# A change to a kernel

A Trainium2 kernel in Tile. Each change is traced through the code before it is run; then its result is given, and at the end why.

## The inputs

From the reference program:

~~~python
D_MODEL = 1024
BATCH = 1
SEQ = 512
DEPTH = 1
CHUNK = 64
N_META = 16
Q_BLOCK = 128
EPS = 1e-6
GLA_HEADS = 4
GLA_DK = 64
GLA_DV = 128
GLA_GATE_RANK = 16
GLA_TAU = 16.0
GLA_QK = GLA_HEADS * GLA_DK
GLA_VW = GLA_HEADS * GLA_DV
MLA_HEADS = 4
MLA_Q_RANK = 256
MLA_KV_RANK = 128
MLA_NOPE = 128
MLA_ROPE = 64
MLA_V = 128
MLA_OUT = MLA_HEADS * MLA_V
ROPE_BASE = 10000.0
D_MIX = GLA_VW + MLA_OUT
IN_WIDTHS = (GLA_QK, GLA_QK, GLA_VW, GLA_VW, GLA_GATE_RANK, MLA_Q_RANK, MLA_KV_RANK, MLA_ROPE)
D_IN = sum(IN_WIDTHS)
N_GROUPS = 8
EXPERTS_PER_GROUP = 8
N_EXPERTS = N_GROUPS * EXPERTS_PER_GROUP
TOP_K = 2
D_EXPERT = 512
MOE_BLOCK = 128
HG_HEADS = 8
HG_DK = 64
HG_DV = 64
HG_WIDTH = HG_HEADS * HG_DK
CONV_WIDTH = 512
CONV_K = 3
N_BRANCH = 2
PEER_HEADS = 8
PEER_NKEYS = 128
PEER_N = PEER_NKEYS * PEER_NKEYS
PEER_QDIM = 256
PEER_HALF = PEER_QDIM // 2
PEER_TOPK = 16
PEER_BLOCK = 128
IN_SPLITS = [HG_WIDTH] * 4 + [CONV_WIDTH] * 3 + [N_BRANCH * D_MODEL]
def setup_inputs(seed=0):
    out = dict(first_inputs(seed))
    for name, value in second_inputs(seed + 1).items():
        if name != "x":
            out[name + "_2"] = value
    return out
def setup_inputs(seed=0):
    import zlib
    import numpy as np
    out = dict(_drawn_inputs(seed))
    spreads = {}
    factors = {'mla_q_norm': 4.65,
     'mla_kv_norm': 3.791,
     'router_group_b': 11.61,
     'router_expert_b': 12.656,
     'hg_lb_logits_2': 4.142,
     'hg_out_norm_g_2': 12.171,
     'norm_final_g_2': 23.859,
     'gla_b_a': 3.236,
     'gla_out_norm': 6.238,
     'ffn_norm': 3.574,
     'norm_ffn_g_2': 10.805}
    for name, (base, spread) in spreads.items():
        noise = np.random.default_rng([zlib.crc32(name.encode()), seed]).standard_normal(out[name].shape)
        drawn = base * np.exp(spread * noise) if base else spread * noise
        out[name] = __import__('jax').numpy.asarray(drawn.astype(out[name].dtype))
    for name, factor in factors.items():
        out[name] = (out[name] * factor).astype(out[name].dtype)
    return out
~~~

## The kernel

This version passes the check below. Parts that the changes do not touch are left out, as marked.

~~~python
import math
from contextlib import ExitStack
from itertools import chain
import numpy as np
import concourse.bass as bass
import concourse.tile as tile
from concourse import mybir
from concourse._compat import with_exitstack
FT = mybir.dt.float32
FR = mybir.dt.float32r
BF = mybir.dt.bfloat16
F16 = mybir.dt.float16
I32 = mybir.dt.int32
U32 = mybir.dt.uint32
I8 = mybir.dt.int8
AF = mybir.ActivationFunctionType
OP = mybir.AluOpType
AX = mybir.AxisListType
PS = bass.MemoryType.PSUM
D = 1024
T = 512
NM = 16
L = T + NM
HL = L // 2
EPS = 1e-6
RING = 4
NEG = -1.0e30
_VECS = [("mix_norm", 8), ("gla_b_a", 2), ("gla_out_norm", 4), ("mla_q_norm", 2), ("mla_kv_norm", 1),
# ... lines 29 to 31 left out
VOFF = {}
# ... lines 33 to 36 left out
NV = _o
CONSTS = ["ident", "ones", "chunk_causal", "before", "blk4", "ones64"]
class K:
    pass
def _dbg(k, name, ap):
    if k.dbg is not None and name in k.dbg:
        k.nc.sync.dma_start(k.dbg[name], ap)
def split(k, pool, src, shape, tag, bufs, tags=None):
    nc = k.nc
    th, tl = tags or (tag + "h", tag + "l")
    hi = pool.tile(shape, FR, name=tag + "h", tag=th, bufs=bufs)
    lo = pool.tile(shape, FR, name=tag + "l", tag=tl, bufs=bufs)
    nc.scalar.activation(hi, src, AF.Copy)
    nc.vector.tensor_tensor(lo, src, hi.bitcast(FT), op=OP.subtract)
    return hi, lo
def mm3(k, outs, wh, wl, xh, xl, first=True, last=True):
    nc = k.nc
    kc = wh.shape[1]
    for c in range(kc):
        for n, (w, x) in enumerate(((wh, xh), (wh, xl), (wl, xh))):
            for o, s in outs:
                nc.tensor.matmul(o, w[:, c, :], x[:, c, s], start=first and c == 0 and n == 0,
                                 stop=last and c == kc - 1 and n == 2)
def phase_a(k):
# ... lines 61 to 64 left out
    with ExitStack() as ctx:
        sb = ctx.enter_context(tc.tile_pool(name="a_sb", bufs=1, reuse_waits="tile"))
        wk = ctx.enter_context(tc.tile_pool(name="a_wk", bufs=2, reuse_waits="tile"))
        pools = ctx.enter_context(ExitStack())
        ps = pools.enter_context(tc.tile_pool(name="a_ps", bufs=2, reuse_waits="tile", space=PS))
        def pm(n=1, parts=128):
            if n == 1:
                t = ps.tile([128, 512], FT, name="mm", tag="mm", bufs=4)
            else:
                t = ps.tile([128, 2, 512], FT, name="uu", tag="uu", bufs=2)
            return t
        gain = lambda n, c: k.vecs[:, VOFF[n] + c:VOFF[n] + c + 1]
        xg = [sb.tile([128, 8, L], FR, name=f"xg{i}", tag="big", bufs=2) for i in range(2)]
        xh, xl = xg
        rstd = sb.tile([128, L], FT, name="rstd")
        pss = pm(2)
        rope = sb.tile([128, 2, L], FT, name="rope")
        wa2 = sb.tile([80, 256], FT, name="wa2")
        nc.scalar.dma_start(wa2[64:80], I["w_a2"])
        rmask = sb.tile([128, L], FT, name="rmask")
# ... lines 85 to 87 left out
        mrow = sb.tile([1, 128], BF, name="mrow")
        nc.gpsimd.memset(mrow[:, 0:64], 1.0)
        nc.gpsimd.memset(mrow[:, 64:128], 0.0)
        nrow = sb.tile([1, 64], BF, name="nrow")
        nc.gpsimd.memset(nrow, NEG)
        for c in range(8):
# ... lines 94 to 97 left out
            sq = wk.tile([128, L], FT, name="sq", tag="t528", bufs=5)
# ... lines 99 to 102 left out
        sq = wk.tile([128, L], FT, name="sums", tag="t528", bufs=5)
# ... lines 104 to 109 left out
        rcol = sb.tile([128, 5], FT, name="rcol")
# ... lines 111 to 115 left out
        def wunit(w, c0, M, kc=8):
            return split(k, wk, w[:, :, c0:c0 + M], [128, kc, M], f"w{kc}", 2)
        def evac(dst, p, s=None):
            if s is None:
                nc.vector.tensor_tensor(dst.rearrange("p (a b) -> p a b", a=2), p[:dst.shape[0], :, :HL],
                                        r2[:dst.shape[0]], op=OP.mult)
            else:
                nc.vector.tensor_tensor(dst, p, rstd[:, s], op=OP.mult)
        def unit528(w, c0, M, dst):
            wh, wl = wunit(w, c0, M)
            p = pm(2)
            mm3(k, [(p[:M, i, :HL], s) for i, s in enumerate(halves)], wh, wl, xh, xl)
            evac(dst, p)
        def unit512(w, c0, dst):
            wh, wl = wunit(w, c0, 128)
            p = pm()
            mm3(k, [(p, X0)], wh, wl, xh, xl)
            evac(dst, p, X0)
        w = k.load(I["w_in0"], [128, 8, 208])
        nc.sync.dma_start(rope, I["rope"])
        X = sb.tile([80, L], FT, name="X")
        unit528(w, 128, 80, X)
        kv = sb.tile([128, L], FT, name="kv", tag="s2")
        unit528(w, 0, 128, kv)
        w = k.load(I["w_ink"], [128, 8, 256])
        kq = sb.tile([128, 4, L], FT, name="kq", tag="s10")
# ... lines 142 to 146 left out
        b = sb.tile([128, 2, L], FT, name="b", tag="s4")
        for c in range(2):
# ... lines 149 to 152 left out
            xa = wk.tile([128, L], FT, name="xa", tag="t528", bufs=5)
            e = wk.tile([128, L], FT, name="e", tag="t528", bufs=5)
            la = wk.tile([128, L], FT, name="la", tag="t528", bufs=5)
# ... lines 156 to 163 left out
        qz = sb.tile([128, 2, T], FT, name="qz")
# ... lines 165 to 170 left out
        dec = sb.tile([128, 2, 8], FT, name="dec")
        ke = sb.tile([128, 2, T], FT, name="ke")
        k2 = sb.tile([128, 2, L], FT, name="k2")
        for c in range(2):
            last = bx(c)[:, :, 63:64]
            nc.scalar.activation(dec[:, c], bx(c)[:, :, 63], AF.Exp, scale=1.0 / 16)
            eb = wk.tile([128, T], FT, name="eb", tag="t528", bufs=5)
            en = wk.tile([128, T], FT, name="en", tag="t528", bufs=5)
            el = wk.tile([128, L], FT, name="el", tag="t528", bufs=5)
# ... lines 180 to 187 left out
            nc.vector.tensor_tensor(ke[:, c], kz[:, c, X0], en, op=OP.mult)
            nc.vector.tensor_tensor(k2[:, c], kz[:, c], el, op=OP.mult)
        wv = [k.load(I["w_inv"][i], [128, 4, 512]) for i in range(2)]
        vz = sb.tile([128, 5, 512], FT, name="vz", tag="vz")
        pv = [pm() for _ in range(4)] + [pm(2)[:, 0]]
        for c in range(8):
            if c % 2 == 0:
                wh, wl = split(k, wk, wv[c // 4][:, c % 4:c % 4 + 2, :], [128, 2, 512], "w8", 2)
            for j in range(5):
                t0 = NM + 128 * j if j < 4 else 0
                for n, (x, w) in enumerate(((xh, wh), (xh, wl), (xl, wh))):
                    nc.tensor.matmul(pv[j], x[:, c, t0:t0 + 128], w[:, c % 2, :], start=c == 0 and n == 0,
                                     stop=c == 7 and n == 2)
        for j in range(5):
            pr = 128 if j < 4 else NM
            nc.scalar.activation(vz[:pr, j], pv[j][:pr], AF.Copy, scale=rcol[:pr, j:j + 1])
        def latent(z, n, cols, norm):
            kc = len(z)
            p = pm(2)
            sl = halves if cols == L else (slice(0, T),)
            for c in range(kc):
                sq = wk.tile([128, L], FT, name="sq2", tag="t528", bufs=5)
                nc.scalar.activation(sq[:, :cols], z[c], AF.Square)
                for i, s in enumerate(sl):
                    nc.tensor.matmul(p[:, i, :s.stop - s.start], k.ones, sq[:, s], start=c == 0, stop=c == kc - 1)
            rs = wk.tile([128, L], FT, name="rs", tag="t528", bufs=5)
            if cols == L:
                nc.scalar.activation(rs.rearrange("p (a b) -> p a b", a=2), p[:, :, :HL], AF.Sqrt,
                                     scale=1.0 / n, bias=k.eps)
            else:
                nc.scalar.activation(rs[:, :cols], p[:, 0], AF.Sqrt, scale=1.0 / n, bias=k.eps)
            nc.vector.reciprocal(rs[:, :cols], rs[:, :cols])
            hl = sb.tile([128, 2, kc, cols], FR, name=norm, tag="s5" if kc == 1 else "s8")
            hi, lo = hl[:, 0], hl[:, 1]
            for c in range(kc):
                y = wk.tile([128, L], FT, name="y", tag="t528", bufs=5)[:, :cols]
                nc.vector.scalar_tensor_tensor(y, z[c], gain(norm, c), rs[:, :cols], op0=OP.mult, op1=OP.mult)
                nc.scalar.activation(hi[:, c], y, AF.Copy)
                nc.vector.tensor_tensor(lo[:, c], y, hi[:, c].bitcast(FT), op=OP.subtract)
            return hi, lo
        kvh, kvl = latent([kv], 128, L, "mla_kv_norm")
        qlh, qll = latent([ql[:, 0], ql[:, 1]], 256, T, "mla_q_norm")
        _dbg(k, "qlh", qlh.bitcast(FT))
        _dbg(k, "qll", qll.bitcast(FT))
        k2t = sb.tile([128, 5, 256], FT, name="k2t")
        for j in range(5):
            t0, n = (NM + 128 * j, 128) if j < 4 else (0, NM)
            p = pm()
            for c in range(2):
                nc.tensor.transpose(p[:n, 128 * c:128 * c + 128], k2[:, c, t0:t0 + n], k.ident)
            nc.vector.tensor_copy(k2t[:n, j], p[:n, 0:256])
        S = sb.tile([128, 2, 8, 128], FT, name="S")
        p0 = pm()
        for c in range(2):
            pz = [pm(), pm()]
            at = lambda i: p0[:, 128 * c:128 * c + 128] if i == 0 else pz[(i - 1) % 2][:, (i - 1) // 2 * 128:][:, :128]
            for i in (0, 1, 3, 5, 7, 2, 4, 6):
                r0, r1, j = (0, NM, 4) if i == 0 else (64 * ((i - 1) % 2), 64 * ((i - 1) % 2) + 64, (i - 1) // 2)
                for a in range(2):
                    h = 2 * c + a
                    nc.tensor.matmul(at(i)[64 * a:64 * a + 64], k2t[r0:r1, j, 64 * h:64 * h + 64],
                                     vz[r0:r1, j, 128 * h:128 * h + 128], start=True, stop=True)
            nc.vector.tensor_copy(S[:, c, 0], at(0))
            for i in range(1, 8):
                nc.vector.scalar_tensor_tensor(S[:, c, i], S[:, c, i - 1], dec[:, c, i - 1:i], at(i),
                                               op0=OP.mult, op1=OP.add)
        sr = sb.tile([128, 4, T], FT, name="sr")
        for i in range(2):
            w = k.load(I["w_inr"][i], [128, 8, 256])
            for c in range(2):
                unit512(w, 128 * c, sr[:, 2 * i + c])
                nc.scalar.activation(sr[:, 2 * i + c], sr[:, 2 * i + c], AF.Silu)
        wkv = k.load(I["w_kvb"], [128, 1, 1024])
        wqb = k.load(I["w_qb"], [128, 2, 1024])
        qkn = sb.tile([128, 8, L], FT, name="qkn", tag="big", bufs=2)
        kn, qn = qkn[:, 0:4], qkn[:, 4:8, :T]
        vm = sb.tile([128, 5, 512], FT, name="vm", tag="s10")
        wh, wl = split(k, wk, wkv[:, :, 512:], [128, 1, 512], "w8", 2)
        for j in range(5):
            t0 = NM + 128 * j if j < 4 else 0
            p = pm()
            for n, (x, y) in enumerate(((kvh, wh), (kvh, wl), (kvl, wh))):
                nc.tensor.matmul(p, x[:, 0, t0:t0 + 128], y[:, 0], start=n == 0, stop=n == 2)
            pr = 128 if j < 4 else NM
            nc.scalar.activation(vm[:pr, j], p[:pr], AF.Copy)
        qr = sb.tile([128, 2, T], FT, name="qr", tag="s4")
        def query(u):
            wh, wl = split(k, wk, wqb[:, :, 128 * u:128 * u + 128], [128, 2, 128], "w8", 2)
            p = pm()
            mm3(k, [(p, slice(0, T))], wh, wl, qlh, qll)
            return p
        def mla_in(h):
            wh, wl = split(k, wk, wkv[:, :, 128 * h:128 * h + 128], [128, 1, 128], "w8", 2)
            p = pm(2)
            mm3(k, [(p[:, i, :HL], s) for i, s in enumerate(halves)], wh, wl, kvh, kvl)
            nc.scalar.activation(kn[:, h].rearrange("p (a b) -> p a b", a=2), p[:, :, :HL], AF.Copy)
            nc.vector.tensor_copy(qn[:, h], query(h))
            if h % 2 == 0:
                c = h // 2
                nc.vector.tensor_tensor(qr[:, c], query(4 + c), rope[:, 0, X0], op=OP.mult)
                t = wk.tile([128, T], FT, name="t", tag="t528", bufs=5)
                nc.vector.tensor_tensor(t, query(6 + c), rope[:, 1, X0], op=OP.mult)
                nc.vector.tensor_tensor(qr[:, c], qr[:, c], t, op=OP.add)
        mla_in(0)
        kr = sb.tile([128, L], FT, name="kr", tag="s2")
        t = wk.tile([128, L], FT, name="ts", tag="t528", bufs=5)
        nc.vector.tensor_copy(t[0:32], X[32:64])
        nc.vector.tensor_copy(t[32:64], X[0:32])
        nc.vector.tensor_tensor(kr[0:64], X[0:64], rope[0:64, 0], op=OP.mult)
        nc.vector.tensor_tensor(t[0:64], t[0:64], rope[0:64, 1], op=OP.mult)
        nc.vector.tensor_tensor(kr[0:64], kr[0:64], t[0:64], op=OP.add)
        nc.vector.tensor_copy(kr[64:128], kr[0:64])
        gy = sb.tile([128, 2, 4, T], FR, name="gy", tag="big", bufs=2)
        def gla(h):
            c, a = h // 2, h % 2
            rows = slice(64 * a, 64 * a + 64)
            p = pm()
            for j in range(4):
                s = slice(128 * j, 128 * j + 128)
                nc.tensor.matmul(p[:, s], ke[rows, c, s], qz[rows, c, s], start=True, stop=True)
            att = wk.tile([128, 4, 128], FT, name="att", tag="t528", bufs=5)
            nc.vector.tensor_tensor(att, p.rearrange("p (a b) -> p a b", a=4),
                                    k.cmask[:, None, :].to_broadcast([128, 4, 128]), op=OP.mult)
            po = pm()
            for j in range(4):
                nc.tensor.matmul(po[:, 128 * j:128 * j + 128], vz[:, j, 128 * h:128 * h + 128], att[:, j],
                                 start=True, stop=False, skip_group_check=True)
                for i in range(2):
                    s = slice(128 * j + 64 * i, 128 * j + 64 * i + 64)
                    nc.tensor.matmul(po[:, s], S[rows, c, 2 * j + i], qz[rows, c, s], start=False, stop=True,
                                     skip_group_check=True)
            sq = wk.tile([128, T], FT, name="sqo", tag="t528", bufs=5)
            nc.scalar.activation(sq, po, AF.Square)
            p2 = pm()
            nc.tensor.matmul(p2, k.ones, sq, start=True, stop=True)
            rs = wk.tile([128, T], FT, name="rso", tag="t528", bufs=5)
            nc.scalar.activation(rs, p2, AF.Sqrt, scale=1.0 / 128, bias=k.eps)
            nc.vector.reciprocal(rs, rs)
            y = wk.tile([128, T], FT, name="yo", tag="t528", bufs=5)
            nc.vector.tensor_tensor(y, po, rs, op=OP.mult)
            nc.vector.scalar_tensor_tensor(y, y, gain("gla_out_norm", h), sr[:, h], op0=OP.mult, op1=OP.mult)
            nc.scalar.activation(gy[:, 0, h], y, AF.Copy)
            nc.vector.tensor_tensor(gy[:, 1, h], y, gy[:, 0, h].bitcast(FT), op=OP.subtract)
        scale = 192.0 ** -0.5
        def mla_scores(h, j):
            a, c = h % 2, h // 2
            rows = slice(64 * a, 64 * a + 64)
            N = NM + 128 * (j + 1)
            q = slice(128 * j, 128 * j + 128)
            p = pm(2)
            parts = [(0, 0, N)] if N <= 512 else [(0, 0, HL), (1, HL, L)]
            for n, (i, a0, a1) in enumerate(parts):
                nc.tensor.matmul(p[:, i, :a1 - a0], qn[:, h, q], kn[:, h, a0:a1], start=True, stop=False,
                                 skip_group_check=True)
                nc.tensor.matmul(p[:, i, :a1 - a0], qr[rows, c, q], kr[rows, a0:a1], start=False,
                                 stop=False, skip_group_check=True)
            i, a0, a1 = parts[-1]
            nc.tensor.matmul(p[:, i, a1 - a0 - 64:a1 - a0], mrow, nrow, start=False, stop=True,
                             skip_group_check=True)
            np_ = len(parts)
            w_ = parts[0][2]
            src = p[:, :np_, :w_]
            mx = wk.tile([128, 4], FT, name="mx", bufs=4)
            nc.vector.tensor_reduce(mx[:, 0:1], src, axis=AX.XY, op=OP.max, negate=True)
            nc.vector.tensor_scalar(mx[:, 1:2], mx[:, 0:1], scale, None, op0=OP.mult)
            P = wk.tile([128, L], FT, name="P", tag="P", bufs=3)
            Pv = P[:, :N]
            nc.scalar.activation(Pv.rearrange("p (a b) -> p a b", a=np_), src, AF.Exp, scale=scale,
                                 bias=mx[:, 1:2], accum_out=mx[:, 2:3])
            nc.vector.reciprocal(mx[:, 3:4], mx[:, 2:3])
            nc.vector.tensor_scalar(Pv, Pv, mx[:, 3:4], None, op0=OP.mult)
            return P
        def mla_out(h, j, P, po):
            pt = pm()
            pt2 = pm()
            nc.tensor.transpose(pt2[:NM, 0:128], P[:, 0:NM], k.ident)
            for kt in range(j + 1):
                nc.tensor.transpose(pt[:, 128 * kt:128 * kt + 128], P[:, NM + 128 * kt:NM + 128 * kt + 128], k.ident)
            PT = wk.tile([128, 5, 128], FT, name="PT", tag="PT", bufs=2)
            nc.scalar.activation(PT[:, 0:j + 1], pt[:, 0:128 * (j + 1)].rearrange("p (a b) -> p a b", b=128), AF.Copy)
            nc.vector.tensor_copy(PT[:NM, 4], pt2[:NM, 0:128])
            o = po[:, 128 * j:128 * j + 128]
            e = slice(128 * h, 128 * h + 128)
            for kt in range(j + 1):
                nc.tensor.matmul(o, vm[:, kt, e], PT[:, kt], start=kt == 0, stop=False, skip_group_check=True)
            nc.tensor.matmul(o, vm[:NM, 4, e], PT[:NM, 4], start=False, stop=True, skip_group_check=True)
        wo = [k.load(I["w_out"][i], [128, 2, 1024]) for i in range(2)]
        def gla_out(u):
            o = slice(128 * u, 128 * u + 128)
            wh, wl = (wk.tile([128, 4, 128], FR, name=f"wo{n}", tag=f"w8{n}", bufs=2) for n in "hl")
            for i in range(2):
                c = slice(2 * i, 2 * i + 2)
                nc.scalar.activation(wh[:, c], wo[i][:, :, o], AF.Copy)
                nc.vector.tensor_tensor(wl[:, c], wo[i][:, :, o], wh[:, c].bitcast(FT), op=OP.subtract)
            p = pm()
            mm3(k, [(p, slice(0, T))], wh, wl, gy[:, 0], gy[:, 1])
            nc.vector.tensor_tensor(hT[:, u, X0], hT[:, u, X0], p, op=OP.add)
        Y = sb.tile([128, 4, T], FT, name="Y", tag="vz")
        steps = [(h, j) for h in range(4) for j in range(4)]
        ahead, Ps = 1, {}
        GA, GO = [0, 1, 2, 3], [5, 6, 8, 9, 11, 12, 14, 15]
        for i in range(len(steps) + ahead):
            if i < len(steps):
                Ps[i] = mla_scores(*steps[i])
                if i in GA:
                    gla(GA.index(i))
            if i >= ahead:
                h, j = steps[i - ahead]
                if j == 0:
                    po = ps.tile([128, 512], FT, name="mm", tag="mm", bufs=4)
                mla_out(h, j, Ps.pop(i - ahead), po)
                if j == 3:
                    nc.scalar.activation(Y[:, h], po, AF.Copy)
                if h < 3 and j == 0:
                    mla_in(h + 1)
                if i in GO:
                    gla_out(GO.index(i))
        pools.close()
        ps8 = ctx.enter_context(tc.tile_pool(name="a_ps8", bufs=1, reuse_waits="tile", space=PS))
        po = [ps8.tile([128, 512], FT, name=f"po{u}") for u in range(8)]
        for c in range(4):
            if c % 2 == 0:
                w = k.load(I["w_out"][2 + c // 2], [128, 2, 1024])
            wh, wl = split(k, wk, w[:, c % 2], [128, 1024], "w8", 2)
            yh, yl = split(k, wk, Y[:, c], [128, T], "ys", 5, ("t528", "t528"))
            for u in range(8):
                o = slice(128 * u, 128 * u + 128)
                for n, (a, y) in enumerate(((wh, yh), (wh, yl), (wl, yh))):
                    nc.tensor.matmul(po[u], a[:, o], y, start=c == 0 and n == 0, stop=c == 3 and n == 2)
        for u in range(8):
            nc.vector.tensor_tensor(hT[:, u, X0], hT[:, u, X0], po[u], op=OP.add)
        _dbg(k, "h1T", hT[:, :, X0])
def group_sums(k, p, c, sq, w=None):
    g = 32 * (c % 4)
    w = k.ones[:, 0:32] if w is None else w.to_broadcast([128, 32])
    k.nc.tensor.matmul(p[g:g + 32], w, sq, start=c < 4, stop=c >= 4, skip_group_check=True)
def group_cols(k, s, out):
    for j in range(T // 128):
        k.nc.tensor.matmul(out[:, j:j + 1], s[:, 128 * j:128 * j + 128], k.pick, start=True, stop=True)
def col_rsqrt(k, pool, v, tag, out=None):
    nc = k.nc
    tt, ts = nc.vector.tensor_tensor, nc.vector.tensor_scalar
    y, t = (pool.tile(list(v.shape), FT, name=f"{tag}{i}", bufs=1) for i in "yt")
    a = nc.scalar.activation(y, v, AF.Sqrt)
    nc.vector.reciprocal(y, y)
    tt(t, y, y, op=OP.mult)
    tt(t, t, v, op=OP.mult)
    ts(t, t, -0.5, 1.5, op0=OP.mult, op1=OP.add)
    out = y if out is None else out
    b = tt(out, y, t, op=OP.mult)
    k.behind = a.ins, b.ins
    return out
def col_rows(k, p, y):
    for j in range(T // 128):
        k.nc.tensor.matmul(p[:, 128 * j:128 * j + 128], y[:, j:j + 1].to_broadcast([128, 128]), k.ident,
                           start=True, stop=True)
def token_rstd(k, wk, ps, x, n, out, tag="sq"):
    nc = k.nc
    p = ps()
    for c in range(len(x)):
        sq = wk.tile([128, T], FT, name="sq", tag=tag, bufs=3)
        nc.scalar.activation(sq, x[c], AF.Square)
        nc.tensor.matmul(p, k.ones, sq, start=c == 0, stop=c == len(x) - 1)
    nc.scalar.activation(out, p, AF.Sqrt, scale=1.0 / n, bias=k.eps)
    nc.vector.reciprocal(out, out)
def phase_b(k):
    tc, nc, I = k.tc, k.nc, k.I
    G, E = 16, 64
    gain = lambda n, c: k.vecs[:, VOFF[n] + c:VOFF[n] + c + 1]
    hx = k.hT[:, :, NM:]
    with ExitStack() as ctx:
        sb = ctx.enter_context(tc.tile_pool(name="b_sb", bufs=1, reuse_waits="tile"))
        wk = ctx.enter_context(tc.tile_pool(name="b_wk", bufs=2, reuse_waits="tile"))
        ps = ctx.enter_context(tc.tile_pool(name="b_ps", bufs=1, reuse_waits="tile", space=PS))
        k.ring2 = (ctx.enter_context(tc.tile_pool(name="b_ring", bufs=10, reuse_waits="tile")), 10)
        def pm(tag="m", bufs=2):
            return ps.tile([128, 512], FT, name="p" + tag, tag=tag, bufs=bufs)
        iof = sb.tile([128, 64], FT, name="iof")
        nc.gpsimd.iota(iof, pattern=[[1, 64]], base=0, channel_multiplier=0, allow_small_or_imprecise_dtypes=True)
        tid = sb.tile([128, 1], FT, name="tid")
        nc.gpsimd.iota(tid, pattern=[[1, 1]], base=1, channel_multiplier=1, allow_small_or_imprecise_dtypes=True)
        io1 = sb.tile([128, T], FT, name="io1")
        nc.gpsimd.iota(io1, pattern=[[1, T]], base=1, channel_multiplier=0, allow_small_or_imprecise_dtypes=True)
        onb = sb.tile([128, 128], BF, name="onb")
        nc.vector.tensor_copy(onb, k.ones)
        trb = sb.tile([128, 128], BF, name="trb")
        nc.vector.tensor_copy(trb, k.before)
        wr = sb.tile([128, 8, 72], FT, name="wr", tag="wr")
        nc.scalar.dma_start(wr, I["w_router"])
        rb = sb.tile([128, 72], FT, name="rb")
        nc.scalar.dma_start(rb, I["router_bias"])
        tt, ts, stt = nc.vector.tensor_tensor, nc.vector.tensor_scalar, nc.vector.scalar_tensor_tensor
        act = nc.scalar.activation
        gb = k.vecs[:, VOFF["ffn_norm"]:VOFF["ffn_norm"] + 8, None].to_broadcast([128, 8, 72])
        tt(wr, wr, gb, op=OP.mult)
        sums = pm("g", 1)
        lgp = [pm(tag) for tag in "xxoo"]
        for n, tag in enumerate(("xs", "xs", "yh", "yl")):
            sq = wk.tile([128, 2, T], FT, name="sq", tag=tag, bufs=1 + (tag == "xs"))
            for c in (2 * n, 2 * n + 1):
                act(sq[:, c % 2], hx[:, c], AF.Square)
                group_sums(k, sums, c, sq[:, c % 2])
        flat = lambda name, dt=FT: wk.tile([128, T], dt, name=name, tag="u", bufs=8)
        sq = flat("sums")
        nc.vector.tensor_copy(sq, sums)
        pt = pm("g", 1)
        group_cols(k, sq, pt)
        v = sb.tile([128, 4], FT, name="v")
        ts(v, pt[:, 0:4], 1.0 / D, EPS, op0=OP.mult, op1=OP.add)
        rstd = col_rsqrt(k, sb, v, "rs")
        u3 = [sb.tile([128, 4, D], BF, name=f"u{n}") for n in range(3)]
        def rows(c4):
            for j in range(4):
                p = pm("m") if c4 or j < 2 else pm("r", 1)
                for c in range(4):
                    nc.tensor.transpose(p[:, 128 * c:128 * c + 128], hx[:, 4 * c4 + c, 128 * j:128 * j + 128], k.ident)
                a, b, c = (u[:, j, 512 * c4:512 * c4 + 512] for u in u3)
                r = flat("r")
                act(a, p, AF.Copy)
                tt(r, p, a, op=OP.subtract)
                act(b, r, AF.Copy)
                nc.gpsimd.tensor_tensor(c, r, b, op=OP.subtract)
        rows(0)
        for c in range(8):
            for j in range(4):
                nc.tensor.matmul(lgp[j][:, 0:72], hx[:, c, 128 * j:128 * j + 128], wr[:, c], start=c == 0, stop=c == 7)
        lt = sb.tile([128, 4, 72], FT, name="lt", tag="wr")
        for j in range(4):
            stt(lt[:, j], lgp[j][:, 0:72], rstd[:, j:j + 1], rb, op0=OP.mult, op1=OP.add)
        gl, el = lt[:, :, 0:8], lt[:, :, 8:72]
        sm = sb.tile([128, 24, 4], FT, name="sm")
        col = lambda i: sm[:, i]
        bc = lambda ap, n: ap[:, :, None].to_broadcast([128, 4, n])
        t8 = sb.tile([128, 4, 8], FT, name="t8")
        io8 = iof[:, None, 0:8].to_broadcast([128, 4, 8])
        io64 = iof[:, None, 0:64].to_broadcast([128, 4, 64])
        nc.vector.tensor_reduce(col(0), gl, axis=AX.X, op=OP.max)
        tt(t8, gl, bc(col(0), 8), op=OP.is_equal)
        stt(t8, t8, -64.0, io8, op0=OP.mult, op1=OP.add)
        nc.vector.tensor_reduce(col(1), t8, axis=AX.X, op=OP.min)
        ts(col(1), col(1), 64.0, None, op0=OP.add)
        t9 = sb.tile([128, 4, 8], FT, name="t9")
        tt(t9, io8, bc(col(1), 8), op=OP.not_equal)
        ml = sb.tile([128, 4, 64], FT, name="ml")
        m8 = sb.tile([128, 4, 8], FT, name="m8")
        i8 = sb.tile([128, 4, 8], U32, name="i8")
        for j in range(4):
            stt(ml[:, j].rearrange("p (a b) -> p a b", b=8), t9[:, j, :, None].to_broadcast([128, 8, 8]), NEG,
                el[:, j].rearrange("p (a b) -> p a b", b=8), op0=OP.mult, op1=OP.add)
            nc.vector.max(m8[:, j], ml[:, j])
            nc.vector.max_index(i8[:, j], m8[:, j], ml[:, j])
        e12 = sb.tile([128, 4, 2], FT, name="e12")
        nc.vector.tensor_copy(e12, i8[:, :, 0:2])
        o1 = sb.tile([128, 4, 64], FT, name="o1")
        o2 = sb.tile([128, 4, 64], FT, name="o2")
        tt(o1, io64, bc(e12[:, :, 0], 64), op=OP.is_equal)
        tt(o2, io64, bc(e12[:, :, 1], 64), op=OP.is_equal)
        mask = sb.tile([128, 4, 64], BF, name="mask")
        tt(mask, o1, o2, op=OP.add)
        pp = pm()
        for j in range(4):
            for jj in range(j + 1):
                nc.tensor.matmul(pp[:, 64 * j:64 * j + 64], trb if jj == j else onb, mask[:, jj],
                                 start=jj == 0, stop=jj == j)
        for j in range(4):
            nc.tensor.matmul(pp[:, 256:320], onb, mask[:, j], start=j == 0, stop=j == 3)
        place = sb.tile([128, 4, 64], FT, name="place")
        stt(place, pp[:, 0:256].rearrange("p (a b) -> p a b", a=4), 1.0, mask, op0=OP.add, op1=OP.mult)
        ts(place, place, -1.0, None, op0=OP.add)
        io32 = iof[:, None, 0:32].to_broadcast([128, 4, 32])
        aux = sb.tile([128, 4, G, 17], BF, name="aux")
        nri = sb.tile([1, 1], I32, name="nri")
        behind = []
        def gather(g, place=place, late=False):
            sg = wk.tile([128, 4, 4, 32], BF, name="sg", bufs=2)
            for j in range(4):
                behind.append(tt(sg[:, j], place[:, j, 4 * g:4 * g + 4, None].to_broadcast([128, 4, 32]), io32,
                                 op=OP.is_equal).ins)
            xs = wk.tile([128, 8, 128], FT, name="xs", bufs=2)
            def part(c4):
                p = pm("x", 2)
                for c in range(4):
                    o = slice(512 * c4 + 128 * c, 512 * c4 + 128 * c + 128)
                    for j in range(4):
                        for n, u in enumerate(u3):
                            nc.tensor.matmul(p[:, 128 * c:128 * c + 128], u[:, j, o], sg[:, j],
                                             start=j == 0 and n == 0, stop=j == 3 and n == 2)
                for c in range(4):
                    act(xs[:, 4 * c4 + c], p[:, 128 * c:128 * c + 128], AF.Copy, scale=gain("ffn_norm", 4 * c4 + c))
            def finish():
                part(1)
                pa = pm("m", 2)
                for j in range(4):
                    nc.tensor.matmul(pa[:, 0:17], sg[:, j], aux[:, j, g], start=j == 0, stop=j == 3)
                ga = wk.tile([128, 4], FT, name="ga", bufs=2)
                t = wk.tile([128, 17], FT, name="gt", bufs=2)
                nc.vector.tensor_copy(t, pa[:, 0:17])
                t3 = t[:, 0:12].rearrange("p (a b) -> p a b", a=3)
                stt(t3, t3, 1.0, k.blk4[:, None, :].to_broadcast([128, 3, 4]), op0=OP.mult, op1=OP.mult,
                    accum_out=ga[:, 0:1])
                tt(ga[:, 2:4], t[:, 12:15:2], t[:, 13:16:2], op=OP.add)
# ... lines 589 to 594 left out
        def experts(g, nxt, after=None, which=None, early=()):
# ... lines 596 to 626 left out
            yh = wk.tile([128, D], FR, name="yh", bufs=1)
            yl = wk.tile([128, D], FR, name="yl", bufs=1)
# ... lines 629 to 639 left out
        with tc.issue_after(behind[-1]):
# ... lines 641 to 654 left out
            rp = sb.tile([128, 3, 4], BF, name="rp")
            rest = sb.tile([128, 4], FT, name="rrest")
# ... lines 657 to 670 left out
            nr = sb.tile([128, 16], FT, name="nr")
# ... lines 672 to 682 left out
        rest = sb.tile([128, 4, 64], FT, name="rest", tag="ml")
# ... lines 684 to 691 left out
LEVELS = (1, 2, 4, 8, 16, 32)
def phase_c(k):
# ... lines 694 to 698 left out
    with ExitStack() as ctx:
        sb = ctx.enter_context(tc.tile_pool(name="c_sb", bufs=1, reuse_waits="tile"))
        wk = ctx.enter_context(tc.tile_pool(name="c_wk", bufs=2, reuse_waits="tile"))
        ps = ctx.enter_context(tc.tile_pool(name="c_ps", bufs=1, reuse_waits="tile", space=PS))
        k.ring2 = (ctx.enter_context(tc.tile_pool(name="c_ring", bufs=2, reuse_waits="tile")), 2)
        hg = ctx.enter_context(ExitStack())
        hp = hg.enter_context(tc.tile_pool(name="c_hg", bufs=2, reuse_waits="tile"))
        def pm(tag="m", bufs=4):
            return ps.tile([128, 512], FT, name="p" + tag, tag=tag, bufs=4)
        def tmp(name, shape=(128, T), dt=FT):
            return wk.tile(list(shape), dt, name=name, tag="t", bufs=5)
        xh, xl = [sb.tile([128, 8, T], FR, name=f"xg{i}", tag="big", bufs=2) for i in range(2)]
        gg = sb.tile([128, 2, 8], FT, name="gg")
# ... lines 712 to 727 left out
        rc = sb.tile([128, 3, 4], FT, name="rc")
# ... lines 729 to 734 left out
        r12 = sb.tile([128, 2, T], FT, name="r12")
# ... lines 736 to 744 left out
        lm = sb.tile([128, 1 + len(LEVELS), 64], I8, name="lm")
# ... lines 746 to 748 left out
        rmask = sb.tile([128, T], FT, name="rmask")
        nc.gpsimd.memset(rmask, 1.0)
        nc.gpsimd.memset(rmask.rearrange("p (a b) -> p a b", b=64)[:, :, 0:1], 0.0)
        lb = sb.tile([128, 6, 4], FT, name="lb")
# ... lines 753 to 762 left out
        def unit(name, i):
            if i % 2 == 0 or (name, i // 2) not in pieces:
                pieces[name, i // 2] = k.load(I["w2_" + name][i // 2], [128, 8, 256])
            w = pieces[name, i // 2]
            if i % 2:
                del pieces[name, i // 2]
            o = 128 * (i % 2)
            wh, wl = split(k, wk, w[:, :, o:o + 128], [128, 8, 128], "w8", 2)
            p = pm()
            mm3(k, [(p, slice(0, T))], wh, wl, xh, xl)
            return p
        v = hp.tile([128, 4, 512], FT, name="v", bufs=1)
# ... lines 775 to 786 left out
        ya = sb.tile([128, 4, T], FT, name="ya")
        yb = sb.tile([128, 4, T], FT, name="yb")
        def hg_in(i):
# ... lines 790 to 795 left out
            z["k"] = hp.tile([128, T], FT, name="k")
            ts(z["k"], f, -1.0, 1.0, op0=OP.mult, op1=OP.add)
            act(f, f, AF.Ln)
            z["b"] = hp.tile([128, T], FT, name="b")
            nc.vector.tensor_tensor_scan(z["b"], rmask, f, 0.0, op0=OP.mult, op1=OP.add)
            p = unit("hq", i)
            z["q"] = hp.tile([128, T], FT, name="q")
# ... lines 803 to 805 left out
            z["g"] = hp.tile([128, T], FT, name="g")
# ... lines 807 to 824 left out
        acc = hp.tile([128, 8, 128], FT, name="acc", bufs=1)
        kxs = [hp.tile([128, T], FT, name=f"kx{i}", bufs=1) for i in range(2)]
        qxs = [hp.tile([128, 2, T // 2], FT, name=f"qx{i}", bufs=1) for i in range(2)]
        for t in (acc, *kxs, *qxs):
            nc.gpsimd.memset(t, 0.0)
        def hg_core(i, z):
            q, kk, b = z["q"], z["k"], z["b"]
            last = c64(b)[:, :, 63:64]
            dec = hp.tile([128, 8], FT, name="dec")
            act(dec, c64(b)[:, :, 63], AF.Exp)
            k2 = hp.tile([128, T], FT, name="k2", bufs=1)
# ... lines 836 to 838 left out
            qe = hp.tile([128, T], FT, name="qe", bufs=1)
# ... lines 840 to 844 left out
            k2t = hp.tile([128, 4, 128], FT, name="k2t", bufs=1)
            act(k2t, p.rearrange("p (a b) -> p a b", a=4), AF.Copy)
            S = hp.tile([128, 8, 128], FT, name="S", bufs=1)
# ... lines 848 to 881 left out
            for n, m in enumerate(LEVELS):
# ... lines 883 to 885 left out
                d = hp.tile([128, T], FT, name="d")
# ... lines 887 to 923 left out
        mp = ctx.enter_context(tc.tile_pool(name="c_mp", bufs=1, reuse_waits="tile"))
        ah, al, bh, bl = (mp.tile([128, 4, T], FR, name=n) for n in ("ah", "al", "bh", "bl"))
        m = mp.tile([128, 8, T], FT, name="m")
# ... lines 927 to 930 left out
        def branch(name, u, h, l):
            if u % 4 == 0:
                pieces[name] = k.load(I["w2_" + name][u // 4], [128, 4, 512])
            o = 128 * (u % 4)
            wh, wl = split(k, wk, pieces[name][:, :, o:o + 128], [128, 4, 128], "w8", 2)
            p = pm("h", 4)
            mm3(k, [(p, slice(0, T))], wh, wl, h, l)
            return p
# ... lines 939 to 947 left out
        mh, ml = [sb.tile([128, 8, T], FR, name=f"m{i}", tag="big", bufs=2) for i in range(2)]
# ... lines 949 to 972 left out
def phase_d(k):
# ... lines 974 to 978 left out
    NJ, JG, TB, ND, NB = 128, 4, 32, 384, 3
    NG = ND // TB
    JS, G0, U0, RT, PE_ = 72, 16, 30, 2, 122
    with ExitStack() as ctx:
        dr = ctx.enter_context(tc.tile_pool(name="d_dram", bufs=1, space=bass.MemoryType.DRAM))
        sb = ctx.enter_context(tc.tile_pool(name="d_sb", bufs=1, reuse_waits="tile"))
        wk = ctx.enter_context(tc.tile_pool(name="d_wk", bufs=2, reuse_waits="tile"))
        pg = ctx.enter_context(tc.tile_pool(name="d_pg", bufs=2, reuse_waits="tile", space=PS))
        early = ctx.enter_context(ExitStack())
        ep = early.enter_context(tc.tile_pool(name="d_ep", bufs=1, reuse_waits="tile"))
        ps = early.enter_context(tc.tile_pool(name="d_ps", bufs=1, reuse_waits="tile", space=PS))
        def pm(tag="a", bufs=3):
            return (pg if tag == "g" else ps).tile([128, 512], FT, name="p" + tag, tag=tag, bufs=bufs)
        def tmp(name, n=T):
            return wk.tile([128, T], FT, name=name, tag="t", bufs=5)[:, :n]
        ek = ep.tile([128, 3584], FT, name="ek", tag="gs", bufs=2)
# ... lines 995 to 998 left out
        el = ep.tile([128, 4096], FT, name="el", tag="gs", bufs=2)
# ... lines 1000 to 1005 left out
        ioe = ep.tile([128, 128, 8], F16, name="ioe")
# ... lines 1007 to 1010 left out
        xh, xl = [sb.tile([128, 8, T], FR, name=f"xg{i}") for i in range(2)]
        ht = sb.tile([128, D], FT, name="ht")
# ... lines 1013 to 1023 left out
        gdr = dr.tile([NG, 128, NJ, TB], FT, name="gdr")
        stage = {}
        pieces = {}
        def u_chunk(j, dst):
            if j % 2 == 0:
                pieces["u"] = k.load(I["peer_u"][j // 2], [128, 2, 1024])
            w = pieces["u"][:, j % 2].rearrange("p (a b) -> p a b", a=8)
            with tc.high_priority(100):
                wh, wl = split(k, wk, w, [128, 8, 128], "w8", 3)
            pace[0] = wh[:, 0, 0:1].bitcast(FT)
            p = pm() if j < JS else pm("g", 2)
            mm3(k, [(p[:, :ND], slice(0, ND))], wh, wl, xh, xl)
            act(dst, p[:, :ND], AF.Gelu)
        def top16(vals, src, idx, n):
            nc.vector.max(vals[:, 0:8], src)
            nc.vector.max_index(idx[:, 0:8], vals[:, 0:8], src)
            r = ep.tile([128, 128], FT, name="rep", tag="rep", bufs=2)[:, :n]
            nc.vector.match_replace(r, vals[:, 0:8], src, -3.0e38)
            nc.vector.max(vals[:, 8:16], r)
            nc.vector.max_index(idx[:, 8:16], vals[:, 8:16], r)
        ia = sb.tile([128, 128], I32, name="ia")
        gg = sb.tile([128, 128], FT, name="gg")
        hk = ep.tile([128, 4, ND], F16, name="hk")
        def first(h):
            w = k.load(I["peer_wq"][h], [128, 8, 256])
            for side in range(2):
# ... lines 1050 to 1059 left out
                ix = ep.tile([128, 4, 16], U32, name="ix", bufs=2)
# ... lines 1061 to 1063 left out
        def second(j):
            top = ep.tile([128, 8, 16], FT, name="top", bufs=2)
            pos = ep.tile([128, 8, 16], U32, name="pos", bufs=2)
# ... lines 1067 to 1074 left out
            sm = ep.tile([128, 8], FT, name="sm", bufs=2)
# ... lines 1076 to 1082 left out
            px = ep.tile([128, 4, 128], U32, name="px", bufs=1)
# ... lines 1084 to 1088 left out
            pxf = ep.tile([128, 4, 128], F16, name="pxf", bufs=1)
            nc.vector.tensor_copy(pxf, px)
            ts(pxf[:, 2], pxf[:, 2], -12.0, None, op0=OP.add)
            pm64 = ep.tile([128, 128], I8, name="pm64", bufs=1)
# ... lines 1093 to 1095 left out
            res = ep.tile([128, 2, 128], FT, name="res", bufs=2)
# ... lines 1097 to 1107 left out
            if j == NB:
                nc.vector.tensor_copy(gg, gt)
                n = ep.tile([128, 128], FT, name="nn", bufs=1)
                stt(n, res[:, 0], 128.0, res[:, 1], op0=OP.mult, op1=OP.add)
                nc.vector.tensor_copy(ia, n)
            else:
# ... lines 1114 to 1119 left out
                g = ep.tile([128, 128], FT, name="g15", bufs=1)
# ... lines 1121 to 1124 left out
        def gates():
            for tb in range(NG):
                gs = ep.tile([128, NJ, TB], FT, name="gs", tag="gs", bufs=2)
                for t8 in range(TB // 8):
                    t0 = tb * TB + 8 * t8
                    c = lambda n: hk[:, n, None, t0:t0 + 8].to_broadcast([128, 128, 8])
                    o1, o2, o3 = (ep.tile([128, 128, 8], F16, name=f"o{n}", bufs=2) for n in range(3))
# ... lines 1132 to 1147 left out
        def residual(po, j, alone=False):
            for c in range(8):
                nc.tensor.matmul(po[c // 4][:, 128 * (c % 4):128 * (c % 4) + 128], hx[:, c, 128 * j:128 * j + 128],
                                 k.ident, start=alone, stop=alone, skip_group_check=True)
        def paced_rows():
            r = sb.tile([128, D], FT, name="rows", bufs=4)
            nc.gpsimd.tensor_copy(r[:, 0:1], pace[0])
            return r
        dots = sb.tile([128, 128], FT, name="dots")
        def gather(rows, n):
            r = paced_rows()
            nc.gpsimd.indirect_dma_start(out=r, out_offset=None, in_=rows,
                                         in_offset=bass.IndirectOffsetOnAxis(ap=ia[:, n:n + 1], axis=0))
            return r
        def gathered_u():
            for n in range(128):
                r = gather(I["peer_u_rows"], n)
                stt(r, r, 1.0, ht, op0=OP.mult, op1=OP.mult, accum_out=dots[:, n:n + 1])
                yield
            act(dots, dots, AF.Gelu)
            tt(dots, dots, gg, op=OP.mult)
        def gathered_v():
            acc = sb.tile([128, D], FT, name="acc")
# ... lines 1171 to 1182 left out
        def pull(g, n):
            for _ in range(n):
                if next(g, 0) == 0:
                    return False
            return True
        def routing():
            for j in (NB, 0, 1, 2):
                yield from second(j)
            yield from gates()
# ... lines 1192 to 1194 left out
        for n in range(JS):
            if n % JG == 0:
                st = stage[n // JG] = dr.tile([128, JG, ND], FT, name=f"st{n // JG}")
# ... lines 1198 to 1206 left out
        lp = ctx.enter_context(tc.tile_pool(name="d_lp", bufs=2, reuse_waits="tile"))
        po = ctx.enter_context(tc.tile_pool(name="d_po", bufs=1, reuse_waits="tile", space=PS))
        for j in range(NB):
            out[j] = [po.tile([128, 512], FT, name=f"o{j}{i}") for i in range(2)]
# ... lines 1211 to 1214 left out
        def ahead(i):
            if i < len(pairs):
                g, n2 = pairs[i]
                if n2 % JG == 0:
                    g4s[g] = lp.tile([128, NG, JG, TB], FT, name="g4", bufs=2)
                    nc.scalar.dma_start(g4s[g], gdr[:, :, JG * g:JG * g + JG].rearrange("b p j t -> p b j t"))
                    if g in stage:
                        gls[g] = lp.tile([128, JG, ND], FT, name="gl", bufs=2)
                        nc.scalar.dma_start(gls[g], stage[g])
                if g not in stage:
                    for n in (n2, n2 + 1):
                        ges[n] = lp.tile([128, ND], FT, name="ge", bufs=4)
                        u_chunk(n, ges[n])
        def add(steps):
            for t, n, wh, wl, vh, vl in steps:
                o = slice(128 * t, 128 * t + 128)
                for a, b in ((wh, vh), (wh, vl), (wl, vh)):
                    for i in range(2):
                        nc.tensor.matmul(out[t][i], a[:, o], b[:, 512 * i:512 * i + 512],
                                         start=n == 0 and a is wh and b is vh, stop=n == NJ - 1 and a is wl,
                                         skip_group_check=True)
                if n == 0:
                    residual(out[t], t)
        ahead(0)
        left = 256 - U0
        for i, (g, n2) in enumerate(pairs):
# ... lines 1241 to 1243 left out
            for j in range(2):
                n = n2 + j
                vh, vl = split(k, lp, vp[:, j], [128, D], "v", 2)
                W = tmp("W", ND)
# ... lines 1248 to 1262 left out
        gain_row = sb.tile([128, D], FT, name="ht")
        nc.scalar.dma_start(gain_row, I["final_gain"])
        for j in [NB] + list(range(NB)):
            y = sb.tile([128, D], FT, name="rows", bufs=4)
            ss = lp.tile([128, 4], FT, name="ss", bufs=4)
# ... lines 1268 to 1277 left out
def body(ctx, tc, I, out, dbg=None, phases="abcd"):
# ... lines 1279 to 1281 left out
    cp = ctx.enter_context(tc.tile_pool(name="consts", bufs=1))
    rg = ctx.enter_context(tc.tile_pool(name="ring", bufs=RING))
    k.ring2, k.nload = (None, 0), 0
    def load(src, shape, which=None):
        three = len(src.shape) == 3
        pool, n2 = k.ring2
        k.nload += 1
        pool = rg if which == 1 or which is None and k.nload % (RING + n2) >= n2 else pool
        t = pool.tile([128, 2048], FT, name="w", tag="w")
        n = math.prod(shape[1:])
        v = t[:, :n]
        v3 = v.rearrange("p (a b) -> p a b", a=shape[1]) if len(shape) == 3 else v
        nc.sync.dma_start(v3 if three else v, src)
        return v3
    k.load = load
    k.hT = cp.tile([128, 8, L], FT, name="hT")
    k.vecs = cp.tile([128, NV], FT, name="vecs")
# ... lines 1299 to 1301 left out
    cst = cp.tile([128, len(CONSTS), 128], FT, name="cst")
    nc.scalar.dma_start(cst, I["consts"])
    k.ident, k.ones, k.cmask, k.before, blk4, k.ones64 = (cst[:, i] for i in range(len(CONSTS)))
    k.blk4, k.pick = blk4[:, 0:4], blk4[:, 4:5]
    k.rcol = cp.tile([128, 2, 4], FT, name="rcol")
    k.eps = cp.tile([128, 1], FT, name="eps")
# ... lines 1308 to 1316 left out
def _fm(w):
    kk, n = w.shape
    return w.reshape(kk // 128, 128, n).transpose(1, 0, 2)
def _pieces(w, n=256):
    return np.ascontiguousarray(np.stack([_fm(w[:, i:i + n]).reshape(128, -1) for i in range(0, w.shape[1], n)]))
def _kpieces(w, kc=2):
    n = w.shape[1]
    return np.ascontiguousarray(w.reshape(-1, kc, 128, n).transpose(0, 2, 1, 3).reshape(-1, 128, kc * n))
def layout(inp):
    g = lambda n: np.asarray(inp[n])
    A = {}
# ... lines 1328 to 1393 left out
def kernel(**inputs):
# ... lines 1395 to 1398 left out
    for n, a in layout(inputs).items():
        arrays["in_" + n] = a
        I[n] = nc.dram_tensor("in_" + n, a.shape, mybir.dt.from_np(a.dtype), kind="ExternalInput").ap()
    out = nc.dram_tensor("out_0", (T, D), FT, kind="ExternalOutput").ap()
# ... lines 1403 to 1407 left out
~~~

## The check

Each version is built for the chip and then run in the instruction-level simulator with its race detector on. The run must end, and the outputs must be finite and agree with the reference within bounds. A version can fail by a data race, a semaphore race, a deadlock, NaN or inf, wrong values, a read of memory that it has not written, or a refusal by the build. The simulator fills memory that was never written with NaN and refuses most reads of bytes that still belong to an earlier tile. Tile gives a tile its slot at its first write; tiles of one tag take their slots in the order in which the code first writes them, while other ready work may be reordered; a deadlock over slots is found when the kernel is built. The race detector takes semaphore waits and drains, with what follows from them, as order. Queue order serves between TensorE's matmuls and transposes, except in the row-tile case below; on another engine it does not order a compute instruction's write after an earlier compute instruction's read, whatever the distance. It also counts as data races, when nothing orders them, two engines on one PSUM bank and 32-partition quadrant, reads included; two matmuls from different row tiles of one tiling mode into one bank and quadrant; and two Pool instructions in which different Q7 cores both read or both write the same 16 partitions, the cores being counted from each operand's start partition. A wait on an engine's compute instruction covers its earlier compute instructions. Most reads of SBUF or PSUM bytes last written under another tensor's name are refused, padding included.

## Change 1, to the kernel above

~~~diff
--- before.py
+++ after.py
@@ -385,7 +385,7 @@
         Y = sb.tile([128, 4, T], FT, name="Y", tag="vz")
         steps = [(h, j) for h in range(4) for j in range(4)]
         ahead, Ps = 1, {}
-        GA, GO = [0, 1, 2, 3], [5, 6, 8, 9, 11, 12, 14, 15]
+        GA, GO = [0, 0, 1, 1], [4,5, 7, 8, 10, 11, 13, 14]
         for i in range(len(steps) + ahead):
             if i < len(steps):
                 Ps[i] = mla_scores(*steps[i])
~~~

### Trace

1. The diff has one hunk, one line.
- `GA` goes from `[0, 1, 2, 3]` to `[0, 0, 1, 1]`. It selects when and with which argument `gla(h)` runs. It touches `gy`, `ke`, `qz`, `S`, `sr`, PSUM tag "mm" and work tag "t528".
- `GO` goes from `[5, 6, 8, 9, 11, 12, 14, 15]` to `[4, 5, 7, 8, 10, 11, 13, 14]`. It selects when `gla_out(u)` runs. It touches `wo`, tags "w8h" and "w8l", one "mm" bank, `gy` and `hT`.

2. `GA` by hand. The consumer is `if i in GA:` followed by `gla(GA.index(i))`, inside `if i < len(steps)`, with `i` running 0 to 16.
- i=0: 0 is in `GA`, and `GA.index(0)` is 0, so `gla(0)` runs.
- i=1: `GA.index(1)` is the first position of 1, which is 2, so `gla(2)` runs.
- i=2, i=3, i=8, i=16: none of these is in `GA`, so nothing runs.
The list looks like two heads per step, but the code makes one call per `i`. The calls are `gla(0)` and `gla(2)`; heads 1 and 3 get none.

3. Question: does anything else write heads 1 and 3 of `gy`? The tile is `gy = sb.tile([128, 2, 4, T], FR, name="gy", tag="big", bufs=2)`. Its only printed writes are `nc.scalar.activation(gy[:, 0, h], y, AF.Copy)` and `nc.vector.tensor_tensor(gy[:, 1, h], y, ...)`, both inside `gla`. No memset covers it, and the loop and its setup are printed in full. With h in {0, 2}, `gy[:, 0, 1]`, `gy[:, 0, 3]`, `gy[:, 1, 1]` and `gy[:, 1, 3]` stay unwritten. At 512 fp32 each, that is bytes 2048–4095, 6144–8191, 10240–12287 and 14336–16383 of each partition's 16384.

4. Question: are those bytes read? `gla_out` calls `mm3(k, [(p, slice(0, T))], wh, wl, gy[:, 0], gy[:, 1])`. In `mm3`, `kc = wh.shape[1]`, and `wh` is `[128, 4, 128]`, so c runs 0 to 3 and every `x[:, c, s]` is streamed. At c=0, head 0 is written. At c=1, n=0, the moving operand is `gy[:, 0, 1, 0:512]`, which nothing has written under that name. The same holds at c=3. The first such call is `gla_out(0)` at i=4, since `GO.index(4)` is 0.

5. What lies in those bytes? The tag "big" has two slots. `xg0` and `xg1` (8·528·4 = 16896 bytes) hold them first, then `qkn`, then `gy`. `gy` therefore gets a slot that held one of the normalised-input halves, which is longer than `gy` and had its x columns read by the earlier projections. The unwritten heads still hold that earlier tile's bytes, rather than fresh memory. The check refuses such a read; it does not merely produce a different number. That settles the kind of failure: stale data under another tile's name.

6. `GO` by hand. Trips i = 4, 5, 7, 8, 10, 11, 13, 14 give u = 0 to 7, each once, so all of `hT[:, u, X0]` is updated. Question: could the earlier first trip run before `wo` is available? `wo` is loaded before the loop, and the ring holds `wkv`, `wqb`, `wo[0]`, `wo[1]` in its four slots (`RING = 4`, `k.ring2` is `(None, 0)` at setup, and phase A's printed lines do not alter it). No new load comes before `pools.close()`. This closes.

7. Slots with the moved calls. "w8h" and "w8l" have two slots each; `gla_out` takes one of each, and its own matmuls finish with them. The last `mla_in(3)` is at i=9, after `gla_out(3)` at i=8, and its tiles are also consumed inside the call. In "mm" (4 banks), the long-lived `po`, plus `pt`, `pt2` and one `gla_out` bank, make at most four in code order, and `pt`, `pt2` are consumed first. At i=1, `gla(2)` comes before `po` is first allocated and uses three banks. No slot cycle appears.

8. `Y` takes the "vz" slot. Its first write is at i=4 (`if j == 3:` with i-1 = 3), after the last `vz` read in `gla(2)` at i=1. For `vz` the skipped heads only remove readers, and unread `sr[:, 1]` and `sr[:, 3]` do no harm. `gla(2)` uses c=1, a=0; its `ke`, `qz` and `S` regions were filled for both c before the loop.

9. Weighing. The certain fault is the missing `gla(1)` and `gla(3)`: every schedule reaches the `gla_out(0)` matmul on `gy[:, 0, 1]` with those bytes never written as `gy`. Wrong values would be the consequence if the read were allowed, but the refused read is met first. No fault was found in the `GO` shift. The forecast is a refused read of another tile's leftover data.

Verdict before the run: it reads memory that it has not written, or goes out of bounds (chance of passing: 2 in 100).

### Result

The version read memory that it had not written, or went out of bounds.

~~~text
RuntimeError: Attempt to read data for sbuf tensor gy_1043 (id: 121) accessed memory that's potentially conflicting with
  - xg0_82 (line 77, id: 11)
~~~

## Trying a fix

Steps 2 to 5 already found it: the message's gy_1043 (id 121) is the tile with two unwritten heads, and xg0_82 (line 77, id 11) the earlier "big" tile. A repair must call `gla` once per entry of the changed `GA`, so its consumer is patched.

~~~diff
--- before.py
+++ after.py
@@ -390,6 +390,7 @@
             if i < len(steps):
                 Ps[i] = mla_scores(*steps[i])
-                if i in GA:
-                    gla(GA.index(i))
+                for n, at_step in enumerate(GA):
+                    if at_step == i:
+                        gla(n)
             if i >= ahead:
                 h, j = steps[i - ahead]
~~~

The loop now calls `gla(0)` and `gla(1)` at i=0, `gla(2)` and `gla(3)` at i=1, so all of `gy` is written before `gla_out(0)` at i=4. Two calls in a row take six "mm" tiles from four banks and eight "t528" tiles from five slots, but each call consumes its own tiles, and `po` is not yet live. `Y` still follows the last `vz` reader. A slot or order fault remains a small risk. Chance of passing: 92 in 100.

The patched version passed the check.

The pass confirms that all four heads of `gy` have a writer before `gla_out(0)`, with the new `GO` in place; the patched version was not run on a chip. The patch cures the fault, gives up no part of the change and adds no wait by hand. `if i in GO:` with `GO.index(i)` decodes its list the same way, so a repeated entry there would drop a call; today's `GO` repeats none.

## Why change 1 failed

The deciding rule is the check's refusal of bytes that still belong to an earlier tile. Before the change, four different entries in `GA` gave every head its call, so `gy` was full before the first `gla_out`. The message does not name the reading instruction; the matmul of step 4 is the likely one. A chip's result would be wrong too: leftover data would enter `hT` in place of two heads (not run).

The trace in hindsight. Steps 2 to 4 decided it and hold. Step 5 left open which of `xg0` and `xg1` had held the slot; the message names `xg0`. Step 5 calls these tiles halves of the normalised input, but `evac` multiplies by `rstd` only after the matmul, which points to the input before that factor; the lines that fill them are left out, and the forecast does not rest on the word. The trace named no second fault, and the failing run, which stopped at the read, could not test the rest of the `GO` shift. The patched version keeps that `GO` and passes, which bears out steps 6 to 8 where they found no fault in the moved `gla_out` calls. In it the last reader of `vz` is `gla(3)`, still at i=1 and so before the first write of `Y` at i=4. `GO` with the old `GA` was not run.

To carry over. When a schedule list is decoded with `list.index(i)`, an edit that repeats a value drops calls: write out the argument of every call and check that each slice read later, here each head of `gy`, still has a writer.
